# Index-projection and spatial-mixing weight loads moved into the preceding phases, and the first norm gain load reordered

A Trainium2 kernel in raw Bass, reviewed for correctness before it was run.

## The reference

~~~python
import jax, jax.numpy as jnp
from jax import lax
import numpy as np
D_MODEL = 1024
BATCH = 1
SEQ = 1024
DEPTH = 2
HEAD_DIM = 64
N_HEADS_A = 8
N_HEADS_B = 8
IDX_HEADS = 4
IDX_DIM = 64
TOPK_MAX = 256
BLOCK_Q = 128
CHUNK = 128
C_WIDTH = 2048
C_GROUPS = 16
D_FF = 2816
EPS = 1e-6
N_EVEN = (DEPTH + 1) // 2
N_ODD = DEPTH // 2
EVEN_WIDTHS = (N_HEADS_A * HEAD_DIM, HEAD_DIM, HEAD_DIM, IDX_HEADS * IDX_DIM, IDX_DIM, IDX_HEADS,
               N_HEADS_B * HEAD_DIM, N_HEADS_B * HEAD_DIM, N_HEADS_B * HEAD_DIM)
EVEN_IN = sum(EVEN_WIDTHS)
EVEN_MIX = (N_HEADS_A + N_HEADS_B) * HEAD_DIM
kernel_name = "hybrid_dsa_stickbreak_gmlp_trunk"
def rms_norm(x, g):
    xf = x.astype(jnp.float32)
    y = xf * lax.rsqrt(jnp.mean(xf * xf, axis=-1, keepdims=True) + EPS)
    return (y * g.astype(jnp.float32)).astype(x.dtype)
def layer_norm(x, g, b):
    xf = x.astype(jnp.float32)
    mu = jnp.mean(xf, axis=-1, keepdims=True)
    var = jnp.mean(jnp.square(xf - mu), axis=-1, keepdims=True)
    y = (xf - mu) * lax.rsqrt(var + EPS)
    return (y * g.astype(jnp.float32) + b.astype(jnp.float32)).astype(x.dtype)
def to_blocks(a, blk):
    b, s = a.shape[:2]
    return jnp.moveaxis(a.reshape(b, s // blk, blk, *a.shape[2:]), 1, 0)
def from_blocks(a):
    a = jnp.moveaxis(a, 0, 1)
    return a.reshape(a.shape[0], a.shape[1] * a.shape[2], *a.shape[3:])
def dsa_attention(q, k, v, qi, ki, wi):
    s_len = k.shape[1]
    topk = min(TOPK_MAX, s_len // 4)
    key_pos = jnp.arange(s_len, dtype=jnp.int32)
    gather = jax.vmap(lambda table, idx: table[idx])
    def block(args):
        qb, qib, wib, start = args
        qpos = start + jnp.arange(BLOCK_Q, dtype=jnp.int32)
        causal = key_pos[None, :] <= qpos[:, None]
        dots = jnp.einsum('bqhd,bsd->bqhs', qib, ki).astype(jnp.float32) * (IDX_DIM ** -0.5)
        score = jnp.einsum('bqh,bqhs->bqs', wib.astype(jnp.float32), jax.nn.relu(dots))
        score = jnp.where(causal[None], score, -jnp.inf)
        _, idx = lax.top_k(score, topk)
        valid = idx <= qpos[None, :, None]
        k_sel = gather(k, idx)
        v_sel = gather(v, idx)
        logits = jnp.einsum('bqhd,bqkd->bhqk', qb, k_sel).astype(jnp.float32) * (HEAD_DIM ** -0.5)
        logits = jnp.where(valid[:, None], logits, -jnp.inf)
        p = jax.nn.softmax(logits, axis=-1).astype(v.dtype)
        return jnp.einsum('bhqk,bqkd->bqhd', p, v_sel)
    starts = jnp.arange(s_len // BLOCK_Q, dtype=jnp.int32) * BLOCK_Q
    out = lax.map(block, (to_blocks(q, BLOCK_Q), to_blocks(qi, BLOCK_Q), to_blocks(wi, BLOCK_Q), starts))
    return from_blocks(out)
def stick_breaking_attention(q, k, v):
    s_len = k.shape[1]
    key_pos = jnp.arange(s_len, dtype=jnp.int32)
    def block(args):
        qb, start = args
        qpos = start + jnp.arange(BLOCK_Q, dtype=jnp.int32)
        strict = (key_pos[None, :] < qpos[:, None])[None, None]
        z = jnp.einsum('bqhd,bshd->bhqs', qb, k).astype(jnp.float32) * (HEAD_DIM ** -0.5)
        log_fail = jnp.where(strict, jax.nn.log_sigmoid(-z), 0.0)
        after = lax.cumsum(log_fail, axis=3, reverse=True) - log_fail
        a = jnp.where(strict, jnp.exp(jax.nn.log_sigmoid(z) + after), 0.0)
        return jnp.einsum('bhqs,bshd->bqhd', a.astype(v.dtype), v)
    starts = jnp.arange(s_len // BLOCK_Q, dtype=jnp.int32) * BLOCK_Q
    out = lax.map(block, (to_blocks(q, BLOCK_Q), starts))
    return from_blocks(out)
def spatial_gating(h, w_in, w_s, b_s, g_v, b_v, w_out):
    b, s_len, _ = h.shape
    z = jax.nn.gelu(h @ w_in)
    u, v = jnp.split(z, 2, axis=-1)
    v = layer_norm(v, g_v, b_v)
    v = v.reshape(b, s_len // CHUNK, CHUNK, C_GROUPS, C_WIDTH // C_GROUPS)
    w = w_s * jnp.tril(jnp.ones((CHUNK, CHUNK), w_s.dtype))
    sv = jnp.einsum('gts,bnsgc->bntgc', w, v) + b_s.T[None, None, :, :, None]
    return (u * sv.reshape(b, s_len, C_WIDTH)) @ w_out
def swiglu(h, w_in, w_out):
    gate, up = jnp.split(h @ w_in, 2, axis=-1)
    return (jax.nn.silu(gate) * up) @ w_out
def setup_inputs(seed: int = 0) -> dict:
    key = jax.random.key(seed)
    ks = jax.random.split(key, 14)
    f32 = jnp.float32
    nrm = lambda k, shape, fan_in: jax.random.normal(k, shape, f32) * (fan_in ** -0.5)
    return {
        "x": jax.random.normal(ks[0], (BATCH, SEQ, D_MODEL), f32),
        "norm_gains": 1.0 + 0.02 * jax.random.normal(ks[1], (DEPTH, 4, D_MODEL), f32),
        "w_in_even": nrm(ks[2], (N_EVEN, D_MODEL, EVEN_IN), D_MODEL),
        "w_out_even": nrm(ks[3], (N_EVEN, EVEN_MIX, D_MODEL), EVEN_MIX),
        "w_in_odd": nrm(ks[4], (N_ODD, D_MODEL, 2 * C_WIDTH), D_MODEL),
        "spatial_w": nrm(ks[5], (N_ODD, C_GROUPS, CHUNK, CHUNK), CHUNK),
        "spatial_b": 1.0 + 0.02 * jax.random.normal(ks[6], (N_ODD, C_GROUPS, CHUNK), f32),
        "v_norm_gain": 1.0 + 0.02 * jax.random.normal(ks[7], (N_ODD, C_WIDTH), f32),
        "v_norm_bias": 0.02 * jax.random.normal(ks[8], (N_ODD, C_WIDTH), f32),
        "w_out_odd": nrm(ks[9], (N_ODD, C_WIDTH, D_MODEL), C_WIDTH),
        "w_ffn_in": nrm(ks[10], (DEPTH, D_MODEL, 2 * D_FF), D_MODEL),
        "w_ffn_out": nrm(ks[11], (DEPTH, D_FF, D_MODEL), D_FF),
    }
def reference(x, norm_gains, w_in_even, w_out_even, w_in_odd, spatial_w, spatial_b,
              v_norm_gain, v_norm_bias, w_out_odd, w_ffn_in, w_ffn_out):
    b, s_len, _ = x.shape
    split_points = np.cumsum(EVEN_WIDTHS)[:-1].tolist()
    h = x
    for layer in range(DEPTH):
        g = norm_gains[layer]
        a = rms_norm(h, g[0])
        i = layer // 2
        if layer % 2 == 0:
            proj = a @ w_in_even[i]
            qa, ka, va, qi, ki, wi, qb, kb, vb = jnp.split(proj, split_points, axis=-1)
            ya = dsa_attention(qa.reshape(b, s_len, N_HEADS_A, HEAD_DIM), ka, va,
                               qi.reshape(b, s_len, IDX_HEADS, IDX_DIM), ki,
                               wi * (IDX_HEADS ** -0.5))
            yb = stick_breaking_attention(qb.reshape(b, s_len, N_HEADS_B, HEAD_DIM),
                                          kb.reshape(b, s_len, N_HEADS_B, HEAD_DIM),
                                          vb.reshape(b, s_len, N_HEADS_B, HEAD_DIM))
            y = jnp.concatenate([ya.reshape(b, s_len, -1), yb.reshape(b, s_len, -1)], axis=-1) @ w_out_even[i]
        else:
            y = spatial_gating(a, w_in_odd[i], spatial_w[i], spatial_b[i],
                               v_norm_gain[i], v_norm_bias[i], w_out_odd[i])
        h = h + rms_norm(y, g[1])
        f = swiglu(rms_norm(h, g[2]), w_ffn_in[layer], w_ffn_out[layer])
        h = h + rms_norm(f, g[3])
    return h
_drawn_inputs = setup_inputs
def setup_inputs(seed=0):
    import zlib
    import numpy as np
    out = dict(_drawn_inputs(seed))
    spreads = {}
    factors = {}
    for name, (base, spread) in spreads.items():
        noise = np.random.default_rng([zlib.crc32(name.encode()), seed]).standard_normal(out[name].shape)
        drawn = base * np.exp(spread * noise) if base else spread * noise
        out[name] = __import__('jax').numpy.asarray(drawn.astype(out[name].dtype))
    for name, factor in factors.items():
        out[name] = (out[name] * factor).astype(out[name].dtype)
    return out
~~~

## The kernel before

This version passed the check below.

Parts that the change does not touch are left out, as marked.

~~~python
import numpy as np
import concourse.bass as bass
from concourse import mybir
F32 = mybir.dt.float32
BF16 = mybir.dt.bfloat16
I32 = mybir.dt.int32
ACT = mybir.ActivationFunctionType
ALU = mybir.AluOpType
P = 128
D = 1024
S = 1024
NT = S // P
KD = D // P
BANK = 512
HD = 64
HEADS = 8
PAIRS = HEADS // 2
IDX_HEADS = 4
TOPK = 256
CW = 2048
CG = CW // P
FF = 2816
KF = FF // P
EPS = 1e-6
MASKED = -1.0e30
NEG_SCORE = -3.0e38
Z_CAP = 40.0
QSCALE = HD ** -0.5
WI_SCALE = IDX_HEADS ** -0.5 * HD ** -0.5
C_QA, C_KA, C_VA, C_QI, C_KI, C_WI = 0, 512, 576, 640, 896, 960
C_QB, C_KB, C_VB = 964, 1476, 1988
SEL_TILES = list(range(TOPK // P, NT))
NSEL = len(SEL_TILES)
def seen(t):
    return P * (t + 1)
SCORE_AT = {t: sum(seen(u) for u in SEL_TILES if u < t) for t in SEL_TILES}
SCORE_W = sum(seen(u) for u in SEL_TILES)
MASK_AT = [sum(seen(u) for u in range(t)) for t in range(NT)]
MASK_W = sum(seen(u) for u in range(NT))
KB = 1024
# ... lines 41 to 48 left out
SELECT_BITS = 31
SELECT_LATE = 4
SELECT_EARLY = SELECT_BITS - SELECT_LATE
class Select:
# ... lines 53 to 63 left out
    STEP = NSEL + 4
# ... lines 65 to 102 left out
class Trunk:
    def __init__(self, nc, io):
        self.nc, self.io = nc, io
        def at(name, shape, dt, kb):
            return nc.alloc_sbuf_tensor_at(name, shape, dt, offset=SBUF0 + int(kb * KB))
# ... lines 108 to 115 left out
        self.stat = at("stat", [P, 96], F32, 221.5)
        self.wi = at("wi", [P, NT, IDX_HEADS], F32, 222)
        self.small = at("small", [P, 96], F32, 222.125)
        self.g_post = at("g_post", [P, D], F32, 184)
        self.g_pre = at("g_pre", [P, D], F32, 188)
        self.ysb = at("ysb", [P, 4, D], F32, 192)
        self.scr = [at(f"scr{i}", [P, D], F32, 208 + 4 * i) for i in range(3)]
# ... lines 123 to 131 left out
        self.score = at("score", [P, SCORE_W], F32, 187)
        self.w_idx = at("w_idx", [P, KD, 388], F32, 128)
        self.tmp = [at(f"tmp{i}", [P, S], F32, 204 + 4 * i) for i in range(4)]
        self.head_ops = [[{k: at(f"{k}{b}{e}", [P, S], BF16, o + 6 * e + 2 * i)
                           for i, k in enumerate(("q_hl", "k_hh", "k_ll"))} for e in range(2)]
                         for b, o in ((0, 166), (1, 64))]
        self.att = [at(f"att{i}", [P, S], F32, kb) for i, kb in enumerate((76, 208, 212, 216, 44))]
        self.rank = at("rank", [P, S], F32, 203.5)
        self.junk8 = at("junk8", [P, SCORE_W], mybir.dt.uint8, 203.5)
        self.acc = [at(f"acc{e}", [P, S], F32, 32 + 4 * e) for e in range(2)]
        self.o_b = at("o_b", [P, NT, P], F32, 40)
        self.o_a = at("o_a", [P, NT, P], F32, 187)
        self.ff = at("ff", [P, KF, 2, S], BF16, 96)
        self.v = at("v", [P, CG, NT, P], F32, 96)
        self.uv = at("uv", [P, CG, 2, S], BF16, 96)
        self.sw = at("sw", [P, CG, P], F32, 160)
        self.swT = at("swT", [P, CG, P], F32, 168)
        self.sbias = at("sbias", [P, CG, P], F32, 176)
        self.rows_l = at("rows_l", [2, CW], F32, 184)
        self.rows_r = at("rows_r", [2, CW], F32, 192)
        self.vgain = at("vgain", [P, CG], F32, 200)
        self.vgain_rows = at("vgain_rows", [CG, P], F32, 204)
        self.vstat = at("vstat", [P, NT, 8, 6], F32, 201)
        self.vmv = at("vmv", [P, NT, 2], F32, 203)
        self.vr = at("vr", [P, 6, NT], F32, 203.25)
        self.ps = nc.alloc_psum_tensor("ps", [P, 8, BANK], F32)
        self.landed = [self.sem(f"w_landed{s}") for s in range(2)]
        self.hi_done = self.sem("w_hi_done")
        self.lo_done = self.sem("w_lo_done")
        self.w_used = self.sem("w_used")
        self.out_sems = {}
        self.unheard = self.sem("unheard")
        self.dve_chain = Chain(self.sem("dve_chain"))
        self.base = 0
    def sem(self, name):
        return self.nc.alloc_semaphore(name)
    def banks(self, b):
        return self.flat(b, 2 * BANK)
    def flat(self, b, w):
        return self.ps[:, :, :].rearrange("p b n -> p (b n)")[:, b * BANK:b * BANK + w]
    def load_group(self, sp, start, it, s, moves):
        if not isinstance(it, int) or start + it > 0:
            sp.wait_ge(self.lo_done, start + 2 * it + s - 1)
        for dst, src in moves:
            sp.dma_start(dst, src).then_inc(self.landed[s], 16)
    def split_hi(self, act, start, it, s, width=2048):
        act.wait_ge(self.landed[s], (start // 2 + it + 1) * 32)
        if not isinstance(it, int) or start + it > 0:
            act.wait_ge(self.w_used, start + 2 * it + s - 1)
        act.activation(self.w_hi[s][:, 0:width], self.stage[s][:, 0:width], ACT.Copy).then_inc(self.hi_done, 1)
    def split_lo(self, pool, start, it, s, width=2048):
        pool.wait_ge(self.hi_done, start + 2 * it + s + 1)
        pool.tensor_tensor(self.w_lo[s][:, 0:width], self.stage[s][:, 0:width], self.w_hi[s][:, 0:width],
                           ALU.subtract).then_inc(self.lo_done, 1)
    def runs(self, a, b):
        if a < b and a % 2:
            yield "one", a
            a += 1
        if b - a >= 4:
            yield "pairs", (a // 2, b // 2)
# ... lines 192 to 212 left out
    def load_next(self, sp, groups, src):
        if src is not None:
            for s in range(2):
                self.load_group(sp, self.base + groups, 0, s, src(s, s))
    def cols(self, w, c0, width=256):
        view = w.rearrange("(k p) n -> p k n", p=P)
        def src(n, s):
            dst = self.stage[s][:, 0:KD * width].rearrange("p (k n) -> p k n", k=KD)
            c = bass.ds(n * width + c0, width)
            return [(dst[:, k:k + KD // 2, :], view[:, k:k + KD // 2, c]) for k in (0, KD // 2)]
        return src
    def gate_up(self, w):
        view = w.rearrange("(k p) (a n) -> p a k n", p=P, a=2)
        def src(n, s):
            dst = self.stage[s][:, :].rearrange("p (k a n) -> p a k n", k=KD, a=2)
            return [(dst[:, a, :, :], view[:, a, :, bass.ds(n * P, P)]) for a in range(2)]
        return src
    def rows(self, w, groups):
        view = w.rearrange("(r p) n -> r p n", p=P)
        def src(n, s, off=None):
            if off is None:
                off = groups if n >= groups else 0
            dst = self.stage[s][:, :].rearrange("p (k n) -> p k n", k=2)
            return [(dst[:, k, :], view[n * 2 + (k - 2 * off)] if isinstance(n, int) else
                     view[bass.ds(n * 2 + (k - 2 * off), 1)].rearrange("r p n -> (r p) n")) for k in range(2)]
        return src
# ... lines 239 to 274 left out
        link(dve, dve.tensor_tensor(f, r0, r0, ALU.mult))
        link(dve, dve.tensor_tensor(f, f, v, ALU.mult))
        link(dve, dve.tensor_scalar(f, f, -0.5, 1.5, ALU.mult, ALU.add))
        link(dve, dve.tensor_tensor(out, r0, f, ALU.mult))
    def dve_rstd(self, dve, which, a, b):
        self.dve_rsqrt(dve, *(self.stat_at(which, kind, a, b) for kind in (1, 2, 3, 4, 5)))
    def rstd(self, which, t):
        return self.stat_at(which, 5, t, t + 1)
    def turned_psum(self, t):
        b = 2 * (t % 4)
        return self.ps[:, b:b + 2, :].rearrange("p b (k n) -> p (b k) n", n=P)
    def pe_turn(self, pe, t, src):
        for k in range(KD):
            ins = pe.transpose(self.turned_psum(t)[:, k, :], src[:, k * P:(k + 1) * P], self.ident[:, :])
        return ins
    def xT_part(self, part, t):
        return self.xT[:, :, part, t * P:(t + 1) * P]
    def phase_start(self, first_src):
        nc, io = self.nc, self.io
        x_landed = [self.sem(f"x_landed{t}") for t in range(NT)]
        gain_landed, const = self.sem("s_gain"), self.sem("s_const")
        squared, mean, root, normed = self.sem("s_sq"), self.sem("s_mean"), self.sem("s_root"), self.sem("s_normed")
        turned, hi, lo = self.sem("s_turned"), self.sem("s_hi"), self.sem("s_lo")
        with nc.Block() as block:
            @block.sync
            def _(sp):
                for t in range(NT):
                    sp.dma_start(self.h[:, t, :], io["x"][t * P:(t + 1) * P, :]).then_inc(x_landed[t], 16)
                sp.dma_start(self.g_pre[:, :], io["gain"][0, 0, :].partition_broadcast(P)).then_inc(gain_landed, 16)
                for s in range(2):
                    self.load_group(sp, 0, 0, s, first_src(s, s))
            @block.gpsimd
            def _(pool):
                pool.memset(self.ident[:, :], 0.0).then_inc(const, 1)
                pool.memset(self.neg_ones[:, :], -1.0).then_inc(const, 1)
                pool.wait_ge(const, 2)
                pool.affine_select(out=self.ident[:, :], in_=self.ident[:, :], compare_op=ALU.not_equal, fill=1.0,
                                   base=0, pattern=[[-1, P]], channel_multiplier=1).then_inc(const, 1)
                pool.affine_select(out=self.neg_tri[:, :], in_=self.neg_ones[:, :], compare_op=ALU.is_ge, fill=0.0,
                                   base=0, pattern=[[-1, P]], channel_multiplier=1).then_inc(const, 1)
                for s in range(2):
                    self.split_lo(pool, 0, 0, s)
            @block.scalar
            def _(act):
                def squares(p):
                    for t in (2 * p, 2 * p + 1):
                        act.wait_ge(x_landed[t], 16)
                        if t:
                            act.wait_ge(squared, t)
                        self.act_square(act, 1, t, self.h[:, t, :], self.scr[2][:, :]).then_inc(squared, 1)
                    act.wait_ge(mean, p + 1)
                    self.act_root(act, 1, 2 * p, 2 * p + 2).then_inc(root, 1)
                def write_hi(t):
                    act.wait_ge(turned, t + 1)
                    act.activation(self.xT_part(0, t), self.turned_psum(t), ACT.Copy).then_inc(hi, 1)
                for p in range(3):
                    squares(p)
# ... lines 332 to 339 left out
            def _(dve):
                def norm(p):
# ... lines 342 to 345 left out
                    for t in (2 * p, 2 * p + 1):
                        if t >= 4:
                            dve.wait_ge(turned, t - 3)
                        dve.scalar_tensor_tensor(out=self.ysb[:, t % 4, :], in0=self.h[:, t, :],
                                                 scalar=self.rstd(1, t), in1=self.g_pre[:, :],
                                                 op0=ALU.mult, op1=ALU.mult).then_inc(normed, 1)
                def write_lo(t):
                    dve.wait_ge(hi, t + 1)
                    dve.tensor_copy(self.xT32[:, :, t * P:(t + 1) * P], self.turned_psum(t))
                    dve.tensor_tensor(self.xT_part(1, t), self.turned_psum(t), self.xT_part(0, t),
                                      ALU.subtract).then_inc(lo, 1)
                dve.wait_ge(gain_landed, 16)
                for p in range(3):
                    norm(p)
# ... lines 360 to 365 left out
            def _(pe):
                pe.wait_ge(const, 4)
                for t in range(NT):
# ... lines 369 to 371 left out
                    self.pe_turn(pe, t, self.ysb[:, t % 4, :]).then_inc(turned, 1)
    def phase_ffn_in(self, name, w, next_src):
        nc, G = self.nc, KF
        gate_ready, silu_done, mult_done = self.sem(name + "_gate"), self.sem(name + "_silu"), self.sem(name + "_mult")
# ... lines 376 to 383 left out
        with nc.Block() as block:
            @block.sync
            def _(sp):
                self.run_load(sp, G, self.gate_up(w))
                self.load_next(sp, G, next_src)
            @block.gpsimd
            def _(pool):
# ... lines 391 to 423 left out
    def phase_out(self, x, K, w, g_post, g_pre, next_src):
        nc = self.nc
        G = K // 2
        base = self.base
        names = ("gain y_ready y_copied y_squared y_mean y_root scaled added h_squared h_mean h_root "
                 "normed turned hi lo out").split()
        if not self.out_sems:
            self.out_sems = {n: [self.sem("out_" + n), 0] for n in names}
        q = {n: self.out_sems[n][0] for n in names}
        past = {n: self.out_sems[n][1] for n in names}
        more = 2 if next_src is not None else 0
        last = g_pre is None
        def wait(eng, name, n):
            eng.wait_ge(q[name], past[name] + n)
# ... lines 438 to 442 left out
        with nc.Block() as block:
            @block.sync
            def _(sp):
                sp.dma_start(self.g_post[:, :], g_post.partition_broadcast(P)).then_inc(q["gain"], 16)
                if not last:
                    sp.dma_start(self.g_pre[:, :], g_pre.partition_broadcast(P)).then_inc(q["gain"], 16)
                self.run_load_twice(sp, w, G)
                self.load_next(sp, 2 * G, next_src)
                if last:
                    for t in range(NT):
                        wait(sp, "added", t + 1)
                        sp.dma_start(self.io["out"][t * P:(t + 1) * P, :], self.h[:, t, :]).then_inc(q["out"], 16)
                    wait(sp, "out", 16 * NT)
            @block.tensor
# ... lines 457 to 554 left out
            def _(dve):
# ... lines 556 to 567 left out
                def pre(p):
# ... lines 569 to 574 left out
                    for t in (2 * p, 2 * p + 1):
                        if t >= 4:
                            wait(dve, "turned", t - 3)
                        dve.scalar_tensor_tensor(out=self.ysb[:, t % 4, :], in0=self.h[:, t, :],
                                                 scalar=self.rstd(1, t), in1=self.g_pre[:, :],
                                                 op0=ALU.mult, op1=ALU.mult).then_inc(q["normed"], 1)
                def lo(t):
                    wait(dve, "hi", t + 1)
                    dve.tensor_tensor(self.xT_part(1, t), self.turned_psum(t), self.xT_part(0, t),
                                      ALU.subtract).then_inc(q["lo"], 1)
                wait(dve, "gain", 16 if last else 32)
                for t in range(4):
                    wait_y(dve, t)
                    dve.tensor_copy(self.ysb[:, t, :], self.banks(2 * t)).then_inc(q["y_copied"], 1)
                post(0)
                post(1)
                pre(0)
                pre(1)
                post(2)
                post(3)
                if not last:
                    pre(2)
                    for t in range(4):
                        lo(t)
                    pre(3)
                    for t in range(4, NT):
                        lo(t)
        self.base += 2 * G
        for n, per_phase in dict(gain=32, y_ready=6, y_copied=4, y_mean=4, y_root=4, h_mean=4, h_root=4).items():
            self.out_sems[n][1] += per_phase
        for n in "y_squared scaled added h_squared normed turned hi lo".split():
            self.out_sems[n][1] += NT
    def phase_gate_v(self, w, next_src):
        nc, G, base = self.nc, CW // 256, self.base
        y_ready, gelu_done, stats_done = self.sem("v_ready"), self.sem("v_gelu"), self.sem("v_stats")
        with nc.Block() as block:
            @block.sync
            def _(sp):
                self.run_load(sp, G, self.cols(w, CW))
                self.load_next(sp, G, next_src)
            @block.gpsimd
            def _(pool):
                self.run_split(pool, self.split_lo, 2, G + 2)
            @block.tensor
            def _(pe):
                def group(it, s):
                    pe.wait_ge(self.lo_done, base + 2 * it + s + 1)
                    for t in range(NT):
                        if not isinstance(it, int) or s:
                            pe.wait_ge(gelu_done, 16 * it + 8 * s + t - 7)
                        for k in range(KD):
                            ins = self.mm_tokens(pe, self.ps[:, t, 0:256], self.xT, k, slice(t * P, (t + 1) * P),
                                                 s, k * 256, 256, k == 0, k == KD - 1)
                        if t < NT - 1:
                            ins.then_inc(y_ready, 1)
                    ins.then_inc(self.w_used, 1)
                for s in range(2):
                    group(0, s)
                with pe.Fori(1, G // 2) as it:
                    for s in range(2):
                        group(it, s)
            @block.scalar
            def _(act):
                with act.Fori(0, G // 2) as it:
                    for s in range(2):
                        for t in range(NT):
                            if t < NT - 1:
                                act.wait_ge(y_ready, (2 * it + s) * (NT - 1) + t + 1)
                            else:
                                act.wait_ge(self.w_used, base + 2 * it + s + 1)
                            act.activation(self.v[:, bass.ds(4 * it + 2 * s, 2), t, :],
                                           self.ps[:, t, 0:256].rearrange("p (g n) -> p g n", n=P),
                                           ACT.Gelu_apprx_tanh).then_inc(gelu_done, 1)
                        self.split_hi(act, base, it + 1, s)
            @block.vector
            def _(dve):
                with dve.Fori(0, G // 2) as it:
                    for s in range(2):
                        for t in range(NT):
                            dve.wait_ge(gelu_done, (2 * it + s) * NT + t + 1)
                            dve.bn_stats(self.vstat[:, t, 2 * it + s, :],
                                         self.v[:, bass.ds(4 * it + 2 * s, 2), t, :])
        self.base += G
    def phase_mix(self, w_s, b_s, g_v, b_v):
        nc = self.nc
        w_landed, g_landed, r_landed = self.sem("m_w"), self.sem("m_gain"), self.sem("m_rows")
        ones_done, w_turned, w_copied, w_masked = (self.sem("m_ones"), self.sem("m_turned"), self.sem("m_copied"),
                                                   self.sem("m_masked"))
        root_in, root, normed = self.sem("m_root_in"), self.sem("m_root"), self.sem("m_normed")
        sums_ready, sums_copied, bias_ready, bias_copied = (self.sem("m_sums"), self.sem("m_sums_copied"),
                                                            self.sem("m_bias"), self.sem("m_bias_copied"))
        mixed, written = self.sem("m_mixed"), self.sem("m_written")
        g_turned, g_copied = self.sem("m_gain_turned"), self.sem("m_gain_copied")
        with nc.Block() as block:
            @block.sync
            def _(sp):
                sp.dma_start(self.sw[:, :, :], w_s.rearrange("g t s -> t g s")).then_inc(w_landed, 16)
                sp.dma_start(self.vgain_rows[:, :], g_v.rearrange("(g p) -> g p", p=P)).then_inc(g_landed, 16)
                sp.wait_ge(ones_done, 2)
                sp.dma_start(self.rows_l[0:1, :], b_v.rearrange("(a n) -> a n", a=1)).then_inc(r_landed, 16)
                sp.dma_start(self.rows_r[1:2, :].rearrange("a (g t) -> a g t", g=CG),
                             b_s.rearrange("(a g) t -> a g t", a=1)).then_inc(r_landed, 16)
            @block.gpsimd
            def _(pool):
                pool.memset(self.rows_l[:, :], 1.0).then_inc(ones_done, 1)
                pool.memset(self.rows_r[:, :], 0.0).then_inc(ones_done, 1)
                for j in range(4):
                    pool.wait_ge(w_copied, j + 1)
                    quad = self.swT[:, 4 * j:4 * j + 4, :]
                    pool.affine_select(out=quad, in_=quad, compare_op=ALU.is_ge, fill=0.0, base=0,
                                       pattern=[[0, 4], [1, P]], channel_multiplier=-1).then_inc(w_masked, 1)
            @block.tensor
            def _(pe):
                pe.wait_ge(w_landed, 16)
                for g in range(CG):
                    ins = pe.transpose(self.flat(0, CG * P)[:, g * P:(g + 1) * P], self.sw[:, g, :], self.ident[:, :])
                    if g % 4 == 3:
                        ins.then_inc(w_turned, 1)
                pe.wait_ge(g_landed, 16)
                pe.transpose(self.ps[:, 7, 0:CG], self.vgain_rows[:, :], self.ident[0:CG, 0:CG]).then_inc(g_turned, 1)
                pe.wait_ge(g_copied, 1)
                for j in range(4):
                    pe.wait_ge(w_masked, j + 1)
                    pe.matmul(self.ps[0:1, 4 + j, :], self.neg_ones[:, 0:1], self.swT[:, 4 * j:4 * j + 4, :],
                              start=True, stop=True).then_inc(sums_ready, 1)
                pe.wait_ge(r_landed, 32)
                for j in range(4):
                    pe.wait_ge(sums_copied, j + 1)
                    pe.wait_ge(w_copied, j + 1)
                    for g in range(4 * j, 4 * j + 4):
                        ins = pe.matmul(self.ps[:, j, (g % 4) * P:(g % 4 + 1) * P], self.rows_l[:, g * P:(g + 1) * P],
                                        self.rows_r[:, g * P:(g + 1) * P], start=g % 4 == 0, stop=True,
                                        skip_group_check=True)
                    ins.then_inc(bias_ready, 1)
                pe.wait_ge(normed, NT)
                for g in range(CG):
                    b = 2 * (g % 4)
                    if g < 2:
                        pe.wait_ge(bias_copied, 2 * g + 2)
                    elif g < 4:
                        pe.wait_ge(sums_copied, 4)
                    else:
# ... lines 717 to 726 left out
            def _(dve):
# ... lines 728 to 754 left out
                for g in range(CG):
# ... lines 756 to 762 left out
                    ins.then_inc(written, 1)
    def phase_gate_u(self, w, next_src):
        nc, G, base = self.nc, CW // 256, self.base
        even_ready, gelu_done, mult_done, hi, lo = (self.sem("u_" + n) for n in ("even", "gelu", "mult", "hi", "lo"))
        with nc.Block() as block:
            @block.sync
            def _(sp):
                self.run_load(sp, G, self.cols(w, 0))
                self.load_next(sp, G, next_src)
            @block.gpsimd
            def _(pool):
# ... lines 774 to 800 left out
                                       ACT.Gelu_apprx_tanh).then_inc(gelu_done, 1)
                        act.wait_ge(mult_done, g + 1)
                        act.activation(self.uv[:, g, 0, :], self.scr[e][:, :], ACT.Copy).then_inc(hi, 1)
                    self.split_hi(act, base, it + 1, s)
                for s in range(2):
                    group(0, s)
                with act.Fori(1, G // 2) as it:
                    for s in range(2):
                        group(it, s)
            @block.vector
            def _(dve):
                with dve.Fori(0, G // 2) as it:
                    for s in range(2):
                        for e in range(2):
                            g = 4 * it + 2 * s + e
                            dve.wait_ge(gelu_done, g + 1)
                            dve.tensor_tensor(self.scr[e][:, :], self.scr[e][:, :],
                                              self.v[:, g, :, :].rearrange("p n t -> p (n t)"),
                                              ALU.mult).then_inc(mult_done, 1)
                            dve.wait_ge(hi, g + 1)
                            dve.tensor_tensor(self.uv[:, g, 1, :], self.scr[e][:, :], self.uv[:, g, 0, :],
                                              ALU.subtract).then_inc(lo, 1)
        self.base += G
    def col(self, i, n=1):
        return self.small[:, i:i + n]
    def phase_index(self):
        nc = self.nc
        W = self.w_idx
        w_landed = self.sem("i_w")
        ki_ready, qi_ready, wi_ready = self.sem("i_ki"), self.sem("i_qi"), self.sem("i_wi")
        ki_copied, qi_copied, wi_copied = self.sem("i_ki_copied"), self.sem("i_qi_copied"), self.sem("i_wi_copied")
        dots_ready, relu_done, added, fixed = (self.sem("i_dots"), self.sem("i_relu"), self.sem("i_added"),
                                               self.sem("i_fixed"))
        units = [(t, hd) for t in SEL_TILES for hd in range(IDX_HEADS)]
        w_in = self.io["w_in_even"].rearrange("(k p) n -> p k n", p=P)
        with nc.Block() as block:
            @block.sync
            def _(sp):
                for dst, c, n in ((0, C_QI, 320), (320, C_KI, 64), (384, C_WI, IDX_HEADS)):
                    sp.dma_start(W[:, :, dst:dst + n], w_in[:, :, c:c + n]).then_inc(w_landed, 16)
            @block.tensor
            def _(pe):
                def features(b, c0, sem):
                    for half in range(2):
                        for k in range(KD):
                            ins = pe.matmul(self.ps[:, b + half, :], W[:, k, c0:c0 + P],
                                            self.xT32[:, k, half * BANK:(half + 1) * BANK],
                                            start=k == 0, stop=k == KD - 1)
                    ins.then_inc(sem, 1)
                pe.wait_ge(w_landed, 48)
                features(4, 256, ki_ready)
                features(0, 0, qi_ready)
                for t in range(NT):
                    for k in range(KD):
                        ins = pe.matmul(self.ps[:, 6, t * IDX_HEADS:(t + 1) * IDX_HEADS],
                                        self.xT32[:, k, t * P:(t + 1) * P], W[:, k, 384:384 + IDX_HEADS],
                                        start=k == 0, stop=k == KD - 1)
                ins.then_inc(wi_ready, 1)
                features(2, P, qi_ready)
                pe.wait_ge(ki_copied, 1)
                pe.wait_ge(wi_copied, 1)
                for u, (t, hd) in enumerate(units):
                    if u == 0:
                        pe.wait_ge(qi_copied, 1)
                    if u == 1:
                        pe.wait_ge(qi_copied, 2)
                    if u >= 4:
                        pe.wait_ge(relu_done, u - 3)
                    rows = slice(HD * (hd % 2), HD * (hd % 2 + 1))
                    for c in range(0, seen(t), BANK):
                        n = min(BANK, seen(t) - c)
                        ins = pe.matmul(self.flat(2 * (u % 4), c + n)[:, c:c + n],
                                        self.qi[rows, hd // 2, t * P:(t + 1) * P], self.ki[rows, c:c + n],
                                        start=True, stop=True)
                    ins.then_inc(dots_ready, 1)
            @block.scalar
            def _(act):
                act.wait_ge(ki_ready, 1)
# ... lines 879 to 889 left out
            def _(dve):
                dve.wait_ge(wi_ready, 1)
                dve.tensor_scalar(self.wi[:, :, :].rearrange("p t h -> p (t h)"), self.ps[:, 6, 0:NT * IDX_HEADS],
                                  WI_SCALE, None, ALU.mult).then_inc(wi_copied, 1)
                dve.wait_ge(wi_copied, 1)
# ... lines 895 to 905 left out
            def _(pool):
# ... lines 907 to 912 left out
                for i, t in enumerate(SEL_TILES):
                    pool.wait_ge(added, IDX_HEADS * (i + 1))
                    self.drop_future(pool, self.score[:, SCORE_AT[t] + t * P:SCORE_AT[t] + seen(t)],
                                     NEG_SCORE).then_inc(fixed, 1)
# ... lines 917 to 919 left out
    def project_groups(self):
        w = self.io["w_in_even"]
        view = w.rearrange("(k p) n -> p k n", p=P)
        def src(n, s):
            if n < 6:
                return self.cols(w, (C_QB, C_KB, C_QA)[n // 2])(n % 2, s)
            if n == 6:
                dst = self.stage[s][:, 0:KD * P].rearrange("p (k n) -> p k n", k=KD)
                return [(dst[:, :, a * HD:(a + 1) * HD], view[:, :, C_KA:C_KA + HD]) for a in range(2)]
            if n == 7:
                return self.cols(w, C_VA, HD)(0, s)
            return self.cols(w, C_VB)(n - 8, s)
        return src
    def phase_project(self, next_src):
        nc, G, base = self.nc, 10, self.base
        copied, lo, ready = self.sem("p_copied"), self.sem("p_lo"), self.sem("p_ready")
# ... lines 936 to 940 left out
        with nc.Block() as block:
            @block.sync
            def _(sp):
                src = self.project_groups()
                for n in range(2, G):
                    self.load_group(sp, base, n // 2, n % 2, src(n, n % 2))
                self.load_next(sp, G, next_src)
                sp.wait_ge(lo, 8)
                self.stage_pair(sp, 0, self.STICK_KINDS, self.STICK_MATS, self.stick_landed)
# ... lines 950 to 1086 left out
    CREDIT = 1
# ... lines 1088 to 1094 left out
    STICK_KINDS, STICK_MATS = ("q_hl", "k_hh", "k_ll"), {"q_hl": 0, "k_hh": 1, "k_ll": 1}
    def phase_stick(self):
# ... lines 1097 to 1100 left out
        U = 2 * NT
        V = 2 * U
# ... lines 1103 to 1113 left out
        TURN_STEP = U + 3
        with nc.Block() as block:
            @block.sync
            def _(sp):
                self.stage_pair(sp, 1, self.STICK_KINDS, self.STICK_MATS, landed)
# ... lines 1119 to 1304 left out
    def phase_sparse(self):
# ... lines 1306 to 1309 left out
        U = 2 * NT
        V = 2 * U
        N = 2 * NT
# ... lines 1313 to 1320 left out
        with nc.Block() as block:
            @block.sync
            def _(sp):
                for m in range(2, PAIRS):
# ... lines 1325 to 1376 left out
            def copy_p(eng, it, v):
                i, e = tile(v), v % 2
                self.after(eng, q["turned_p"], it, V, v + 1)
                self.after(eng, q["o"], it, V, v - 1)
                dst, src = self.att[2 + e][:, 0:seen(i)], self.flat(4, seen(i))
                ins = eng.activation(dst, src, ACT.Copy) if e == 0 else eng.tensor_copy(dst, src)
                ins.then_inc(q["p_copied"], 1)
            @block.vector
# ... lines 1385 to 1437 left out
                    act.activation(self.xT[:, it * 2 + n // NT, 0, tok(n)], turned_o, ACT.Copy).then_inc(q["hi"], 1)
                with act.Fori(0, PAIRS // 2) as it:
                    raise_p(it, 0)
                    for v in range(V):
                        if v + 1 < V:
                            raise_p(it, v + 1)
                        if v % 2 == 0:
                            copy_p(act, it, v)
                            if v >= 4:
                                hi(it, v // 2 - 2)
                    hi(it, N - 2)
                    hi(it, N - 1)
INPUTS = ("x", "norm_gains", "w_in_even", "w_out_even", "w_in_odd", "spatial_w", "spatial_b",
          "v_norm_gain", "v_norm_bias", "w_out_odd", "w_ffn_in", "w_ffn_out")
def build(nc, a):
    io = {"x": a["x"][0], "out": a["out"][0], "gain": a["norm_gains"], "w_in_even": a["w_in_even"][0]}
    t = Trunk(nc, io)
    g = a["norm_gains"]
    w_out_even, w_in_odd, w_out_odd = a["w_out_even"][0], a["w_in_odd"][0], a["w_out_odd"][0]
    w_up, w_down = a["w_ffn_in"], a["w_ffn_out"]
    t.phase_start(t.project_groups())
    t.phase_index()
    t.phase_project(t.rows(w_out_even, KD // 2))
    t.phase_stick()
    t.phase_sparse()
    t.phase_out(t.xT, KD, w_out_even, g[0, 1, :], g[0, 2, :], t.gate_up(w_up[0]))
    t.phase_ffn_in("ffn0_in", w_up[0], t.rows(w_down[0], KF // 2))
    t.phase_out(t.ff, KF, w_down[0], g[0, 3, :], g[1, 0, :], t.cols(w_in_odd, CW))
    t.phase_gate_v(w_in_odd, t.cols(w_in_odd, 0))
    t.phase_mix(a["spatial_w"][0], a["spatial_b"][0], a["v_norm_gain"][0], a["v_norm_bias"][0])
    t.phase_gate_u(w_in_odd, t.rows(w_out_odd, CG // 2))
    t.phase_out(t.uv, CG, w_out_odd, g[1, 1, :], g[1, 2, :], t.gate_up(w_up[1]))
    t.phase_ffn_in("ffn1_in", w_up[1], t.rows(w_down[1], KF // 2))
    t.phase_out(t.ff, KF, w_down[1], g[1, 3, :], None, None)
def kernel(**inputs):
    import concourse.bacc as bacc
    from concourse.bass_utils import run_bass_kernel_spmd
    nc = bacc.Bacc("TRN2", target_bir_lowering=False, num_devices=1, dynamic_dma_scratch_size=1024)
    arrays = {n: np.ascontiguousarray(inputs[n]) for n in INPUTS}
    aps = {n: nc.dram_tensor(n, arrays[n].shape, F32, kind="ExternalInput").ap() for n in INPUTS}
    aps["out"] = nc.dram_tensor("out", arrays["x"].shape, F32, kind="ExternalOutput").ap()
    build(nc, aps)
    r = run_bass_kernel_spmd(nc, [arrays], core_ids=[0])
    return r.results[0]["out"]
~~~

## The change

The change takes two weight loads off the critical path by issuing each one phase earlier. The index weights `w_idx` are now fetched in `phase_start`, behind the `x` tiles, so `phase_index` can start its matmuls at once. The spatial matrices `sw` are fetched in `phase_gate_v` after its own weight groups, so `phase_mix` can transpose them without waiting for HBM. The first norm gain is also queued right after the first `x` tile, and the two completion semaphores move to `Trunk.__init__` so that both phases see them.

~~~diff
--- before.py
+++ after.py
@@ -159,8 +159,10 @@
         self.hi_done = self.sem("w_hi_done")
         self.lo_done = self.sem("w_lo_done")
         self.w_used = self.sem("w_used")
         self.out_sems = {}
+        self.idx_landed = self.sem("i_w")
+        self.sw_landed = self.sem("m_w")
         self.unheard = self.sem("unheard")
         self.dve_chain = Chain(self.sem("dve_chain"))
         self.base = 0
     def sem(self, name):
@@ -299,9 +301,15 @@
             @block.sync
             def _(sp):
                 for t in range(NT):
                     sp.dma_start(self.h[:, t, :], io["x"][t * P:(t + 1) * P, :]).then_inc(x_landed[t], 16)
-                sp.dma_start(self.g_pre[:, :], io["gain"][0, 0, :].partition_broadcast(P)).then_inc(gain_landed, 16)
+                    if t == 0:
+                        sp.dma_start(self.g_pre[:, :],
+                                     io["gain"][0, 0, :].partition_broadcast(P)).then_inc(gain_landed, 16)
+                for dst, c, n in ((0, C_QI, 320), (320, C_KI, 64), (384, C_WI, IDX_HEADS)):
+                    sp.dma_start(self.w_idx[:, :, dst:dst + n],
+                                 io["w_in_even"].rearrange("(k p) n -> p k n", p=P)[:, :, c:c + n]
+                                 ).then_inc(self.idx_landed, 16)
                 for s in range(2):
                     self.load_group(sp, 0, 0, s, first_src(s, s))
             @block.gpsimd
             def _(pool):
@@ -603,15 +611,16 @@
         for n, per_phase in dict(gain=32, y_ready=6, y_copied=4, y_mean=4, y_root=4, h_mean=4, h_root=4).items():
             self.out_sems[n][1] += per_phase
         for n in "y_squared scaled added h_squared normed turned hi lo".split():
             self.out_sems[n][1] += NT
-    def phase_gate_v(self, w, next_src):
+    def phase_gate_v(self, w, w_s, next_src):
         nc, G, base = self.nc, CW // 256, self.base
         y_ready, gelu_done, stats_done = self.sem("v_ready"), self.sem("v_gelu"), self.sem("v_stats")
         with nc.Block() as block:
             @block.sync
             def _(sp):
                 self.run_load(sp, G, self.cols(w, CW))
+                sp.dma_start(self.sw[:, :, :], w_s.rearrange("g t s -> t g s")).then_inc(self.sw_landed, 16)
                 self.load_next(sp, G, next_src)
             @block.gpsimd
             def _(pool):
                 self.run_split(pool, self.split_lo, 2, G + 2)
@@ -654,11 +663,11 @@
                             dve.wait_ge(gelu_done, (2 * it + s) * NT + t + 1)
                             dve.bn_stats(self.vstat[:, t, 2 * it + s, :],
                                          self.v[:, bass.ds(4 * it + 2 * s, 2), t, :])
         self.base += G
-    def phase_mix(self, w_s, b_s, g_v, b_v):
+    def phase_mix(self, b_s, g_v, b_v):
         nc = self.nc
-        w_landed, g_landed, r_landed = self.sem("m_w"), self.sem("m_gain"), self.sem("m_rows")
+        g_landed, r_landed = self.sem("m_gain"), self.sem("m_rows")
         ones_done, w_turned, w_copied, w_masked = (self.sem("m_ones"), self.sem("m_turned"), self.sem("m_copied"),
                                                    self.sem("m_masked"))
         root_in, root, normed = self.sem("m_root_in"), self.sem("m_root"), self.sem("m_normed")
         sums_ready, sums_copied, bias_ready, bias_copied = (self.sem("m_sums"), self.sem("m_sums_copied"),
@@ -667,9 +676,8 @@
         g_turned, g_copied = self.sem("m_gain_turned"), self.sem("m_gain_copied")
         with nc.Block() as block:
             @block.sync
             def _(sp):
-                sp.dma_start(self.sw[:, :, :], w_s.rearrange("g t s -> t g s")).then_inc(w_landed, 16)
                 sp.dma_start(self.vgain_rows[:, :], g_v.rearrange("(g p) -> g p", p=P)).then_inc(g_landed, 16)
                 sp.wait_ge(ones_done, 2)
                 sp.dma_start(self.rows_l[0:1, :], b_v.rearrange("(a n) -> a n", a=1)).then_inc(r_landed, 16)
                 sp.dma_start(self.rows_r[1:2, :].rearrange("a (g t) -> a g t", g=CG),
@@ -684,9 +692,9 @@
                     pool.affine_select(out=quad, in_=quad, compare_op=ALU.is_ge, fill=0.0, base=0,
                                        pattern=[[0, 4], [1, P]], channel_multiplier=-1).then_inc(w_masked, 1)
             @block.tensor
             def _(pe):
-                pe.wait_ge(w_landed, 16)
+                pe.wait_ge(self.sw_landed, 16)
                 for g in range(CG):
                     ins = pe.transpose(self.flat(0, CG * P)[:, g * P:(g + 1) * P], self.sw[:, g, :], self.ident[:, :])
                     if g % 4 == 3:
                         ins.then_inc(w_turned, 1)
@@ -825,20 +833,14 @@
         return self.small[:, i:i + n]
     def phase_index(self):
         nc = self.nc
         W = self.w_idx
-        w_landed = self.sem("i_w")
         ki_ready, qi_ready, wi_ready = self.sem("i_ki"), self.sem("i_qi"), self.sem("i_wi")
         ki_copied, qi_copied, wi_copied = self.sem("i_ki_copied"), self.sem("i_qi_copied"), self.sem("i_wi_copied")
         dots_ready, relu_done, added, fixed = (self.sem("i_dots"), self.sem("i_relu"), self.sem("i_added"),
                                                self.sem("i_fixed"))
         units = [(t, hd) for t in SEL_TILES for hd in range(IDX_HEADS)]
-        w_in = self.io["w_in_even"].rearrange("(k p) n -> p k n", p=P)
         with nc.Block() as block:
-            @block.sync
-            def _(sp):
-                for dst, c, n in ((0, C_QI, 320), (320, C_KI, 64), (384, C_WI, IDX_HEADS)):
-                    sp.dma_start(W[:, :, dst:dst + n], w_in[:, :, c:c + n]).then_inc(w_landed, 16)
             @block.tensor
             def _(pe):
                 def features(b, c0, sem):
                     for half in range(2):
@@ -846,9 +848,9 @@
                             ins = pe.matmul(self.ps[:, b + half, :], W[:, k, c0:c0 + P],
                                             self.xT32[:, k, half * BANK:(half + 1) * BANK],
                                             start=k == 0, stop=k == KD - 1)
                     ins.then_inc(sem, 1)
-                pe.wait_ge(w_landed, 48)
+                pe.wait_ge(self.idx_landed, 48)
                 features(4, 256, ki_ready)
                 features(0, 0, qi_ready)
                 for t in range(NT):
                     for k in range(KD):
@@ -1462,10 +1464,10 @@
     t.phase_sparse()
     t.phase_out(t.xT, KD, w_out_even, g[0, 1, :], g[0, 2, :], t.gate_up(w_up[0]))
     t.phase_ffn_in("ffn0_in", w_up[0], t.rows(w_down[0], KF // 2))
     t.phase_out(t.ff, KF, w_down[0], g[0, 3, :], g[1, 0, :], t.cols(w_in_odd, CW))
-    t.phase_gate_v(w_in_odd, t.cols(w_in_odd, 0))
-    t.phase_mix(a["spatial_w"][0], a["spatial_b"][0], a["v_norm_gain"][0], a["v_norm_bias"][0])
+    t.phase_gate_v(w_in_odd, a["spatial_w"][0], t.cols(w_in_odd, 0))
+    t.phase_mix(a["spatial_b"][0], a["v_norm_gain"][0], a["v_norm_bias"][0])
     t.phase_gate_u(w_in_odd, t.rows(w_out_odd, CG // 2))
     t.phase_out(t.uv, CG, w_out_odd, g[1, 1, :], g[1, 2, :], t.gate_up(w_up[1]))
     t.phase_ffn_in("ffn1_in", w_up[1], t.rows(w_down[1], KF // 2))
     t.phase_out(t.ff, KF, w_down[1], g[1, 3, :], None, None)
~~~

## The check

The check is the build for the chip, then a run in the instruction-level simulator with its race detector on. The run must end, and the outputs must be finite and agree with the reference within bounds. The ways it can end:

A. it passes
B. a data race: two accesses to the same memory (SBUF, PSUM or DRAM) that nothing orders, a PSUM bank conflict among them
C. a semaphore race: a wait that different increments can meet, or an increment or clear that is not ordered with a wait and can change what the wait sees
D. deadlock or hang: instructions wait on each other for ever, whether the build finds the cycle, the simulator stops, or the run times out
E. NaN or inf turns up in an output or on the way
F. wrong values: finite, but they differ from the reference by more than the check allows
G. a read of memory that was never written or still holds another tile's data, or an access out of bounds
H. the build refuses the kernel: no space, an operand or instruction that the hardware rules do not allow, or a check of the builder such as low-precision accumulation
I. the chip stops the program with an error

## The review, before the run

The main risk is lifetime. Each destination is now written one phase earlier, so it must be free in that phase, and its readers must still wait for the data.

**`w_idx` in `phase_start`.** The tile is [P, 8, 388] fp32, 12416 bytes, so it covers 128 to 140.125 KiB.
- The start phase writes `h`, `xT`, `xT32`, `stage`, `w_hi`, `w_lo`, `ident`, `neg_ones`, `neg_tri`, `stat`, `scr[2]` (216), `ysb` (192–208) and `g_pre` (188–192).
- The last four are at 188 KiB or above, clear of the tile.
- The offsets of the others are not shown, but all of them have to survive `phase_index`. `xT32` is read beside `W` in the same matmuls; `xT`, the staged groups and their splits feed `phase_project`; `h` and the constants are used later still.
- The old version wrote `w_idx` while those were live and passed, so none overlaps it. Nothing earlier used the range.

**Reader of `w_idx`.** Three DMAs add 16 each to `idx_landed`. PE waits `pe.wait_ge(self.idx_landed, 48)`, which is the full total, so a partial sum cannot satisfy it. No other increment exists.

**`sw` in `phase_gate_v`.** `sw` is 16·128·4 = 8 KiB, at 160–168. `v` is 64 KiB at 96–160, so the two touch but do not overlap. The largest dynamic slice of `v` is `4*3+2` plus 2 = 16 = CG, inside the tensor. `vstat` is at 201. `xT`, `w_hi` and `w_lo` were already live when the old `phase_mix` loaded `sw`, so they do not collide either.

**Old contents of 160–168.** This is the place that deserves the least trust. The preceding `phase_out` reads `ff` (96–184) on PE, so the DMA overwrites bytes that PE was reading one phase earlier.
- The DMA sits after `run_load` in SP's stream. The last group there, it=3, s=1, waits `lo_done` ≥ base+6.
- That means `split_lo` of group 5 is done, hence `hi_done` ≥ base+6.
- `split_hi` of group 5 waited `w_used` ≥ base+4, which PE raises after four groups of this phase.
- PE finishes matmuls in order, so all its `ff` reads are over. The write is ordered even without counting on the block boundary.

**Reader of `sw`.** One DMA adds 16, and PE waits `self.sw_landed` at 16 before the transposes. Only PE reads `sw`. Later `ff` writes over this range follow PE's work as before.

**`g_pre`.** It is still one DMA with 16 on `gain_landed`, and `dve.wait_ge(gain_landed, 16)` is unchanged. Only its place in the queue moves.

**Deadlock.** The new DMAs carry no waits. In `phase_start`, `load_group` with start+it = 0 skips its wait. In `phase_gate_v`, `load_next` still follows with the same `lo_done` thresholds. `base` and the counts on `landed` are untouched, because the new loads use their own semaphores.

**Missing SP body in `phase_index`.** A block may omit an engine. SP previously only issued three DMAs there without waiting, so later SP work gains no new freedom. Its loads in `phase_project` still wait on `lo_done` and `lo`.

**DMAs in flight across a block end.** `stage_pair` in `phase_project` already does this.

**Build and indices.** `i_w` and `m_w` are each allocated once, and the total number of semaphores is unchanged. Column slices 640:960, 896:960 (as 320 wide from C_QI, then C_KI, then C_WI) use the same tuples as before. The call arguments match the new signatures: `phase_gate_v(w, w_s, next_src)` and `phase_mix(b_s, g_v, b_v)`. The removed local `w_landed` and `w_in` have no visible remaining users, and the omitted parts belong to engines that had no reason to name them.

**Numerics.** The same data reaches the same operations; no arithmetic changes.

Chances: A 92%, B 3%, C 1%, D 1%, E 0.5%, F 0.5%, G 1%, H 0.5%, I 0.5%.

Forecast: A

## The result

The version passed the check.

## Why

The change moves two loads one phase earlier and keeps a full wait in front of their readers. It holds if each destination is free when the DMA writes it, and if the readers wait for all of the data.

**`sw` in `phase_gate_v`, against old readers.** `sw` occupies 160–168 KiB. `ff` occupies 96–184 KiB, and PE read it in the preceding `phase_out`.
- The DMA stands in SP's stream after `self.run_load(sp, G, self.cols(w, CW))`, whose body is left out. Its last group should be it=3, s=1, where `load_group` waits `lo_done` ≥ base+6.
- Reaching base+6 takes `split_lo` of group 5, which waits `hi_done` ≥ base+6.
- `split_hi` of group 5 (it=2, s=1) waits `w_used` ≥ base+4, which PE reaches after four groups of this phase.
- PE completes matmuls in order, so all its `ff` reads are finished by then.

With the DMA before `run_load`, this phase's group counts would no longer order it. Safety would rest on `phase_out`'s last waits and the block boundary, which the code shown does not spell out (not run). One phase earlier, inside that `phase_out`, it could have overwritten `ff` while PE still needed it (not run).

**`sw` against `v`.** `v` is 16·8·128·4 bytes, 64 KiB from 96, so it ends at 160, where `sw` begins. ACT's highest slice starts at 4·3+2 = 14 and is two wide, which ends exactly at CG = 16. An `sw` offset only a little lower would have put the DMA in a race with the gelu writes (not run).

**`w_idx` in `phase_start`.** It covers 128–140.125 KiB. Of the tiles that need not outlive the phase, `stat`, `ysb`, `g_pre` and `scr[2]` lie at 188 KiB or above. `xT`, `xT32`, `h`, the splits of the first groups and the constants are needed in or after `phase_index`. The earlier version loaded `w_idx` beside them and passed, so they cannot overlap it. `stage` itself is free once its groups are split in `phase_start`, so that argument does not cover it. But `phase_out` on `t.ff` loads weight groups into `stage` while PE reads `ff`, which covers 96–184 KiB, so `stage` lies outside that range. A phase-local scratch tile inside 128–140 KiB could have been safe before the move and a race after it (not run).

**Counts.** Three DMAs add 48 to `idx_landed`, and PE waits `pe.wait_ge(self.idx_landed, 48)`. One DMA adds 16 to `sw_landed`, and PE waits for 16. Nothing else shown increments either. A wait of 16 or 32 on `idx_landed` could have been met by pieces of several DMAs, with `W` only partly loaded (not run). Had the loads shared `landed`, the cumulative threshold `(start // 2 + it + 1) * 32` in `split_hi` would have been reached too soon (not run).

**Progress.** The new DMAs carry no wait. `load_next` and `base` are unchanged, so every `lo_done` threshold keeps its value.

**Gain load.** The `g_pre` DMA only moves forward in SP's queue. `dve.wait_ge(gain_landed, 16)` still guards its reader.

The pass shows that the whole arrangement holds in the simulator. It does not show which ordering the race detector relied on, the counted chain or the block boundary, nor whether the kernel became faster.

## On a chip

A simulator pass does not show that the earlier loads save time on a chip, where, by the Trainium skill's page "DMA: Bandwidth & Descriptors", all queues share the same 16 engines; no timing is shown. That page also says that only the full increment means all data has landed, and the waits for 48 and 16 ask for exactly that. No chip run is shown.

## The review in hindsight

The forecast of A was right. The deciding step was to take the old contents of 160–168 KiB as the least trusted place and follow the counts from `lo_done` through `hi_done` to `w_used`, ending with "The write is ordered even without counting on the block boundary". That chain uses the group at which `run_load` ends, which the review inferred from lines left out.

For `w_idx`, the useful step was to sort the start phase's tiles into those with printed offsets and those that must survive `phase_index`. The earlier pass then covers the second set without their offsets. The raw `stage` buffers, which the review counted in that set, do not belong to it, because the splits in `phase_start` consume them. Their use beside `ff` is what clears them.

One step is weak: that "the omitted parts belong to engines that had no reason to name" the removed locals `w_landed` and `w_in`. That is likelihood, not a check; the successful build is what settles it.

## What to carry to other kernels

When a load moves to an earlier phase, list what is live in that phase in the destination's byte range and who last read or wrote those bytes, then find what puts the DMA after those accesses, such as a counted wait. A version that passed with a tile's data still needed beside the destination is evidence that the two do not overlap; tiles whose data live only in the earlier phase have no such evidence and need a check of their own. If several DMAs that nothing orders share a semaphore, the reader should wait for their full total, and a prefetch should not add to a semaphore whose thresholds do not count it.
